# A change to a kernel

A Trainium2 kernel in Tile. Each change is traced through the code before it is run; then its result is given, and at the end why.

## The inputs

From the reference program:

~~~python
D_MODEL = 1024
BATCH = 1
SEQ = 512
DEPTH = 2
MEM_LEN = 256
D_FF = 2816
CONV_CH = 256
CONV_W = 31
SC_CH = 256
SC_W = 3
N_HEADS = 8
HEAD_DIM = 64
ATT_W = N_HEADS * HEAD_DIM
IDX_HEADS = 4
IDX_DIM = 64
TOPK_MAX = 256
Q_BLOCK = 128
ROPE_THETA = 10000.0
XA_HEADS = 4
XA_DIM = D_MODEL // XA_HEADS
MIX_W = CONV_CH + SC_CH + ATT_W
SPLIT_SIZES = (CONV_CH, CONV_CH,
               SC_CH, SC_CH, SC_CH,
               ATT_W, ATT_W, ATT_W,
               IDX_HEADS * IDX_DIM, IDX_DIM, IDX_HEADS)
N_IN = sum(SPLIT_SIZES)
SPLIT_POINTS = tuple(int(v) for v in np.cumsum(SPLIT_SIZES)[:-1])
IDX_SCALE = (IDX_HEADS ** -0.5) * (IDX_DIM ** -0.5)
EPS = 1e-6
MLA_HEADS = 4
MLA_NOPE = 128
MLA_ROPE = 64
MLA_V = 128
MLA_Q_RANK = 384
MLA_KV_RANK = 256
MLA_ROPE_BASE = 10000.0
GLA_HEADS = 4
GLA_DK = 32
GLA_DV = 64
GLA_GATE_RANK = 16
GLA_GATE_NORM = 16.0
GLA_CHUNK = 64
RET_HEADS = 4
RET_DK = 32
RET_DV = 64
RET_CHUNK = 64
RET_ROPE_BASE = 10000.0
D_IN = sum(IN_SIZES)
def setup_inputs(seed=0):
    out = dict(first_inputs(seed))
    for name, value in second_inputs(seed + 1).items():
        if name != "x":
            out[name + "_2"] = value
    return out
def setup_inputs(seed=0):
    import zlib
    import numpy as np
    out = dict(_drawn_inputs(seed))
    spreads = {}
    factors = {'ffn1_norm': 3.982,
     'conf_ln_g': 4.667,
     'conf_ln_b': 3.669,
     'xa_norm': 8.0,
     'mem_norm': 8.0,
     'ffn2_norm': 3.561,
     'final_norm': 3.674,
     'mla_q_norm_2': 6.896,
     'mla_out_norm_2': 9.217,
     'gla_b_gate_2': 8.0,
     'gla_out_norm_2': 21.883,
     'ret_out_norm_2': 33.301,
     'ffn_norm_2': 3.228,
     'ffn_conv_b_2': 4.66,
     'final_norm_2': 21.581}
    for name, (base, spread) in spreads.items():
        noise = np.random.default_rng([zlib.crc32(name.encode()), seed]).standard_normal(out[name].shape)
        drawn = base * np.exp(spread * noise) if base else spread * noise
        out[name] = __import__('jax').numpy.asarray(drawn.astype(out[name].dtype))
    for name, factor in factors.items():
        out[name] = (out[name] * factor).astype(out[name].dtype)
    return out
~~~

## The kernel

This version passes the check below. Parts that the changes do not touch are left out, as marked.

~~~python
from contextlib import ExitStack
from fractions import Fraction
import numpy as np
import concourse.bass as bass
from concourse import mybir
F32 = mybir.dt.float32
F32R = mybir.dt.float32r
I32 = mybir.dt.int32
AF = mybir.ActivationFunctionType
ALU = mybir.AluOpType
P = 128
D, F, S, M = 1024, 2816, 512, 256
# ... lines 13 to 19 left out
LAG = 8.0
# ... lines 21 to 27 left out
def _feat(w, kt=None):
# ... lines 29 to 36 left out
def prep(inp):
# ... lines 38 to 57 left out
    for l in range(DEPTH):
        w = a["w_in"][l]
        head = np.concatenate([w[:, first], np.zeros((D, P - 68), w.dtype)], 1)
        w1.append(_feat(np.concatenate([head, w[:, order]], 1)))
        wv1.append(_tok(w[:, v], 512, 2))
# ... lines 63 to 70 left out
    cq, ckv, kr, gq, gk, gv, gl, gg, rq, rk, rv, rg = [np.arange(off[i], off[i + 1]) for i in range(12)]
    order = np.concatenate([gq, gk, rq, rk, cq, ckv, gg, rg])
# ... lines 73 to 77 left out
    for l in range(DEPTH):
        w = a["w_in_2"][l]
        head = np.concatenate([w[:, first], np.zeros((D, P - 80), w.dtype)], 1)
        w2.append(_feat(np.concatenate([head, w[:, order]], 1)))
        wv2.append(_tok(w[:, np.concatenate([gv, rv])], 512, 2))
        uq.append(_feat(a["mla_w_uq_2"][l][:, np.concatenate([nope, rope])]))
        ukv.append(_feat(a["mla_w_ukv_2"][l][:, kn]))
        uv.append(_tok(a["mla_w_ukv_2"][l][:, kn + 128], 512, 2))
    o["w_in2"], o["w_v2"] = np.stack(w2), np.stack(wv2)
    o["uq"], o["ukv"], o["uv"] = np.stack(uq), np.stack(ukv), np.stack(uv)
    o["w_out2"] = np.stack([_feat(a["w_out_2"][l]) for l in range(DEPTH)])
    o["gla_w"] = np.ascontiguousarray(a["gla_w_gate_2"])
    c = []
    for l in range(DEPTH):
        for n in ("ffn1_norm", "mix_norm", "xa_norm", "mem_norm", "ffn2_norm"):
            c.append(_cols(a[n][l]))
        for t in range(2):
            c.append(a["conf_dw"][l][:, t * P:(t + 1) * P].T)
        c += [_cols(a["conf_dw_b"][l]), _cols(a["conf_ln_g"][l]), _cols(a["conf_ln_b"][l])]
        for t in range(2):
            c.append(a["sc_dw"][l][:, t * P:(t + 1) * P].T)
    c.append(_cols(a["final_norm"]))
    for l in range(DEPTH):
        for n in ("attn_norm", "mla_q_norm", "mla_kv_norm", "mla_out_norm", "gla_b_gate", "gla_out_norm",
                  "ret_out_norm", "ffn_norm"):
            c.append(_cols(a[n + "_2"][l]))
        for t in range(FT):
            c.append(a["ffn_conv_w_2"][l][:, t * P:(t + 1) * P].T)
        c.append(_cols(a["ffn_conv_b_2"][l]))
    c.append(_cols(a["final_norm_2"]))
# ... lines 108 to 111 left out
def consts():
# ... lines 113 to 127 left out
    cm, sm = np.cos(ang), np.sin(ang) * sgn[:, None]
# ... lines 129 to 136 left out
    kd = np.exp(lg[h4][None, :] * (127.0 - r)[:, None])
    cd = np.exp(lg[h4] * 128.0)[:, None]
    bd = (h4[:, None] == (np.arange(256) // 64)[None, :]).astype(f)
    sc = 32.0 ** -0.5
    o["tab"] = np.stack([cm, sm, cr, sr]).astype(f)
    o["c2"] = np.concatenate([dt * sc, qd, kd * sc, cd, bd, half], 1).astype(f)
    lv = []
    for l in range(7):
        s = 1 << l
        i = np.arange(64)
        lv.append((r[:, None] // (2 * s) == (i // s)[None, :]) & (r[:, None] % (2 * s) < s))
    o["lv"] = np.concatenate(lv, 1).astype(np.int32)
    return o
def drain(*gens):
    for g in gens:
        for _ in g:
            pass
# ... lines 154 to 159 left out
def chain(*gens):
    for g in gens:
        yield from g
class Build:
    def __init__(self, tc, ctx, A, dbg):
        self.tc, self.nc, self.A, self.dbg = tc, tc.nc, A, dbg
        nc = tc.nc
        self.cp = ctx.enter_context(tc.tile_pool(name="cp", bufs=1))
        self.wp = ctx.enter_context(tc.tile_pool(name="wp", bufs=2))
        self.xp = ctx.enter_context(tc.tile_pool(name="xp", bufs=KT))
        self.sp = ctx.enter_context(tc.tile_pool(name="sp", bufs=2))
        self.pa = ctx.enter_context(tc.tile_pool(name="pa", bufs=4, space=bass.MemoryType.PSUM))
        self.pb = ctx.enter_context(tc.tile_pool(name="pb", bufs=3, space=bass.MemoryType.PSUM))
# ... lines 173 to 184 left out
        self.one = self.cp.tile([P, P], F32, name="one")
        nc.gpsimd.memset(self.one, 1.0)
# ... lines 187 to 192 left out
    def weave(self, lead, total, *sides, lag=LAG):
        self.done, spent = 0.0, [0.0] * len(sides)
        self.log, self.pin, self.lag = [], None, lag
        for c in lead:
            self.done += c
            self.aside = True
            for i, (g, need) in enumerate(sides):
                while g is not None and spent[i] < need * self.done / total:
                    n = next(g, None)
                    if n is None:
                        break
                    spent[i] += n
            self.aside = False
        self.log = []
    def mm(self, *a, **k):
        i = self.nc.tensor.matmul(*a, **k).ins
        if self.aside:
            self.log.append((self.done, i.name))
        elif self.log:
            while self.log and self.log[0][0] <= self.done - self.lag:
# ... lines 213 to 216 left out
    def constants2(self, pool):
        nc, A = self.nc, self.A
# ... lines 219 to 223 left out
        at = 0
        for n, w in (("dt", 512), ("qd", 128), ("kd", 128), ("cd", 1), ("bd", 256), ("half", 2)):
            setattr(self, n, k2[:, at:at + w])
            at += w
# ... lines 228 to 234 left out
    def wload(self, src, kt, cols=P):
        nc = self.nc
        n = kt * cols
        raw = self.wp.tile([P, 1024], F32, name="raw", bufs=2)
        hi = self.wp.tile([P, 1024], F32R, name="hi")
# ... lines 240 to 255 left out
    def proj(self, out, src, xs):
        kt = len(xs)
        k = 0
        while k < kt:
            c = min(8, kt - k)
            if kt - k > 8:
                c = -(-(kt - k) // -(-(kt - k) // 8))
            hi, lo = self.wload(src[:, k:k + c], c)
            for j in range(c):
                xh, xl = xs[k + j]
                self.mm3(out, hi[:, j], lo[:, j], xh, xl, k + j == 0, k + j == kt - 1)
                yield 0.65 * out.shape[-1] / S
            k += c
    def proj_tok(self, outs, src, xs, cols):
        mm = self.mm
        g, _, ks, _ = src.shape
# ... lines 272 to 283 left out
        return self.xp.tile([P, S], F32R, name="xh"), self.xp.tile([P, S], F32R, name="xl")
    def split(self, t, g=None, to=None):
        nc = self.nc
        h, l = to or self.operand()
        if g is None:
            nc.scalar.activation(h, t, AF.Copy)
            self.last = nc.vector.tensor_tensor(l, t, h.bitcast(F32), op=ALU.subtract)
        else:
            nc.scalar.activation(h, t, AF.Copy, scale=g)
            self.last = nc.vector.scalar_tensor_tensor(l, t, g, h.bitcast(F32), op0=ALU.mult, op1=ALU.subtract)
        return h, l
    def squares(self, tiles, n=S, scale=None):
        nc = self.nc
        acc = self.sp.tile([P, S], F32, name="acc")[:, :n]
        for k, t in enumerate(tiles):
            c = 1.0 if scale is None else scale[:, k:k + 1]
            if k == 0:
                nc.scalar.activation(acc, t, AF.Square, scale=c)
            else:
                sq = self.sp.tile([P, S], F32, name="sq")[:, :n]
                nc.scalar.activation(sq, t, AF.Square, scale=c)
                nc.gpsimd.tensor_tensor(acc, acc, sq, op=ALU.add)
        return acc
    def turn(self, out, hi, lo):
        self.mm(out, hi, self.identr, start=True, stop=False)
        self.mm(out, lo, self.identr, start=False, stop=True)
    def parts(self, r):
        h, l = [self.sp.tile([P, 32], F32R, name="part", bufs=4)[:, :r.shape[-1]] for _ in range(2)]
# ... lines 312 to 314 left out
    def means(self, accs, by=None):
        by = self.one[:, 0:1] if by is None else by
# ... lines 317 to 325 left out
        return self.sp.tile([P, 32], F32, name="tiny", bufs=8)[:, :n]
    def rsqrt(self, v, out):
# ... lines 328 to 330 left out
        for _ in range(3):
# ... lines 332 to 334 left out
    def rstd(self, accs, d, eps, pool=None, name="tiny", by=None):
        pm = self.means(accs, by)
        n = pm.shape[-1]
        v, r = self.tiny(n), self.tiny(n, pool, name)
        self.nc.vector.tensor_scalar(v, pm, 1.0 / d, eps, op0=ALU.mult, op1=ALU.add)
        self.rsqrt(v, r)
        return r
# ... lines 342 to 348 left out
    def wide(self, r, pool=None, name="rstd"):
        n = r.shape[-1] * P
        o = (pool or self.sp).tile([P, n], F32, name=name)
        self.nc.scalar.activation(o, self.spread(r), AF.Copy)
        return o
# ... lines 354 to 362 left out
    def attend(self, sm, jobs, cost, depth=2):
        nc = self.nc
        def first(j):
# ... lines 366 to 368 left out
            p = sm.tile([P, S], F32, name="p", bufs=depth)[:, :w]
            mx = sm.tile([P, 1], F32, name="mx", bufs=depth + 4)
            sums = sm.tile([P, 1], F32, name="sums", bufs=depth + 4)
# ... lines 372 to 374 left out
            ph = sm.tile([P, S], F32R, name="ph", bufs=depth + 1)[:, :w]
            return self.split(p, sums, to=(ph, sm.tile([P, S], F32R, name="pl", bufs=depth + 1)[:, :w]))
        def turned(i, j, p):
# ... lines 378 to 382 left out
            pT = sm.tile([P, S], F32, name="pT", bufs=2)[:, :w]
# ... lines 384 to 388 left out
        def values(j, pT):
            nkb = j["w"] // P
            for m, o in enumerate(j["outs"]()):
                for kb in range(nkb):
                    self.mm(o, j["v"](kb, m), pT[:, kb * P:(kb + 1) * P], start=kb == 0, stop=kb == nkb - 1)
            late = j["done"]()
            if late is not None:
                more.append(late)
        one, two, more = [], [], []
        def step():
            more[:] = [g for g in more if next(g, None) is not None]
            if len(two) > 0:
                values(*two.pop(0))
            if len(one) > depth or (one and i is None):
                k, j, p = one.pop(0)
                two.append((j, turned(k, j, p)))
        for i, j in enumerate(jobs):
            one.append((i, j, first(j)))
# ... lines 407 to 409 left out
        while one or two or more:
# ... lines 411 to 416 left out
    def ffn(self, xs, rs, gu, dn, conv=None, half=True, mid=None):
        nc = self.nc
        with ExitStack() as c:
# ... lines 420 to 422 left out
            for m in range(FT):
                pg, pu = self.ps(), self.ps()
                drain(self.proj(pg, gu[m, 0], xs))
                if m == 0:
                    rs = rs()
                drain(self.proj(pu, gu[m, 1], xs))
# ... lines 429 to 442 left out
                nc.scalar.activation(t1, t1, AF.Silu)
# ... lines 444 to 447 left out
                hs.append(self.split(t2, to=(h, l)))
                if mid is not None and m == 3:
                    with self.tc.issue_after(self.last.ins):
                        mid()
            for m in range(KT):
                py = self.ps()
                drain(self.proj(py, dn[m], hs))
# ... lines 455 to 458 left out
    def norm(self, g, eps=1e-6, tok=None):
        xs = [self.split(self.x[k], g[:, k:k + 1]) for k in range(KT)]
        if tok is None:
            return xs, lambda: self.wide(self.rstd([self.squares(self.x)], D, eps))
        r = self.rstd([self.squares(self.x)], D, eps, tok, "rtok")
        return xs, self.wide(r), r
    def finish(self, g, out, eps=1e-6):
        nc = self.nc
        x = self.x
        acc = self.squares(x[:-1])
# ... lines 469 to 471 left out
        for i in range(ST):
            for t in (acc, sq):
                self.mm(pm[:, i:i + 1], t[:, i * P:(i + 1) * P], self.one[:, 0:1], start=t is acc, stop=t is sq)
# ... lines 475 to 478 left out
        with self.tc.tile_pool(name="fin", bufs=1) as fp:
# ... lines 480 to 490 left out
    def two_norms(self, gf, ga, pool, eps=1e-6):
# ... lines 492 to 495 left out
        xs = [self.split(x[k], gg[:, k:k + 1]) for k in range(KT)]
        a1, a2 = [self.sp.tile([P, S], F32, name="acc") for _ in range(2)]
# ... lines 498 to 510 left out
        def late():
            r = self.wide(r1)
# ... lines 513 to 515 left out
        return xs, self.wide(rtok), rtok, late()
    def proj_group(self, src, xs, fn, g):
        kt = len(xs)
        for n in range(0, src.shape[0], g):
            hi, lo = self.wload(src[n:n + g], g * kt)
            for i in range(g):
                out = self.ps()
                for j, (xh, xl) in enumerate(xs):
                    self.mm3(out, hi[:, i * kt + j], lo[:, i * kt + j], xh, xl, j == 0, j == kt - 1)
                    yield 0.65
                fn(n + i, out)
    def add_proj(self, src, ys, k0):
        def add(m, py):
            self.nc.vector.tensor_tensor(self.x[m], py, self.x[m], op=ALU.add)
        return self.proj_group(src[:, :, k0:k0 + len(ys)], ys, add, 2)
    def trig(self):
        nc, A = self.nc, self.A
        pi = self.sp.tile([P, S], I32, name="sq")
        nc.gpsimd.dma_start(pi, A["pos"].to_broadcast([P, S]))
        r, k = [self.sp.tile([P, S], F32, name="acc") for _ in range(2)]
# ... lines 536 to 543 left out
        for i in range(6):
            u = Fraction(2) ** (-5 - 8 * i)
            q = (rest // u) * u
            parts.append(float(q))
# ... lines 548 to 575 left out
    def mem_stats(self, rp):
        nc, A = self.nc, self.A
# ... lines 578 to 587 left out
        self.mrt = self.rstd([acc], D, 1e-6, self.cp, "mrt")
        self.mrs = self.wide(self.mrt, self.cp, "mrs")
    def mixer1(self, l, g, conf, sc, gmem, rp, kvp):
        nc, A = self.nc, self.A
        dw, dwb, lng, lnb = conf
        with ExitStack() as c:
            mp = c.enter_context(self.tc.tile_pool(name="mix", bufs=1))
# ... lines 595 to 598 left out
            s4 = lambda: mp.tile([P, S], F32, name="s4", bufs=5)
            xs, rs, rtok = self.norm(g, tok=mp)
            W = A["w_in1"][l]
            cosr = mp.tile([P, S], F32, name="cosr")
            sinr = mp.tile([P, S], F32, name="sinr")
# ... lines 604 to 607 left out
            drain(self.proj(p0, W[0], xs))
            nc.vector.tensor_tensor(wr[64:96], p0[64:96], rs[64:96], op=ALU.mult)
            self.rope(tmp, p0, cosr, sinr, [ki[0:64], ki[64:128]], rows=64)
            wtok = mp.tile([P, 16], F32, name="wtok")
# ... lines 612 to 617 left out
            for t in range(2):
                pq = self.ps()
                drain(self.proj(pq, W[1 + t], xs))
                o = s4()
                self.rope(tmp, pq, cosr, sinr, [o])
                qi.append(o)
            sco = [None]
            for b in range(1, 4):
                w = (b + 1) * P
                sb = mp.tile([P, w], F32, name=f"sco{b}")
# ... lines 628 to 642 left out
                sco.append(sb)
            def topk(*blocks):
                for b in blocks:
                    m8 = mp.tile([P, 8], F32, name=f"m8{b}")
                    for _ in range(TOPK // 8):
# ... lines 648 to 652 left out
            for t in range(2):
                pv, pg = self.ps(), self.ps()
                drain(self.proj(pv, W[3 + t], xs))
                drain(self.proj(pg, W[5 + t], xs))
                sg = tmp()
                h = mp.tile([P, S + 30], F32, name=f"ha{t}")
# ... lines 659 to 663 left out
                ha.append(h)
            ya, yb, kk, qq = [], [], [], []
            vt = [mp.tile([P, S], F32, name=f"v{t}") for t in range(4)]
            def conv():
                acc = []
                for t in range(2):
                    ya.append(s4())
                    acc.append(s4())
# ... lines 672 to 693 left out
            def heads():
                for lst, o0, nm in ((kk, 7, "k"), (qq, 11, "q")):
                    for t in range(4):
                        pp = self.ps()
                        yield from self.proj(pp, W[o0 + t], xs)
                        o = mp.tile([P, S], F32, name=f"{nm}{t}")
                        self.rope(tmp, pp, cosr, sinr, [o])
                        lst.append(o)
                pv = [self.ps() for _ in range(4)]
                yield from self.proj_tok(pv, A["w_v1"][l, 0], xs, 512)
                for t in range(4):
                    nc.scalar.activation(vt[t], pv[t], AF.Copy, scale=rtok[:, t:t + 1])
            def short():
                for t in range(2):
                    pc, ph = self.ps(), self.ps()
                    yield from self.proj(pc, W[15 + t], xs)
                    yield from self.proj(ph, W[17 + t], xs)
# ... lines 711 to 720 left out
                    yield from self.proj(pb, W[19 + t], xs)
                    bt = mp.tile([P, S], F32, name=f"bt{t}")
                    nc.vector.tensor_tensor(bt, pb, rs, op=ALU.mult)
                    nc.vector.tensor_tensor(bt, bt, cv, op=ALU.mult)
                    yb.append(bt)
            cv = conv()
            top, top3 = topk(1, 2), topk(3)
            self.weave(chain(heads(), short()), 93, (top, 24), (cv, 63), (top3, 2))
            drain(top, cv)
            c1.close()
            sm = c.enter_context(self.tc.tile_pool(name="mixs", bufs=2))
            yc = [self.operand() for _ in range(4)]
            jobs = []
            po = {}
            def job(qb, h):
# ... lines 736 to 744 left out
                def done():
                    if h % 2:
                        o = po[qb, hp]
                        self.split(o, to=(yc[hp][0][:, cs], yc[hp][1][:, cs]))
                return dict(w=w, scores=scores, scale=0.125, mask=sco[qb] if qb else self.caus[:, 384:],
                            v=lambda kb, m: vt[kb][:, h * 64:(h + 1) * 64], outs=outs, done=done)
            kT = kvp.tile([P, KT, M], F32, name="kT")
            vm = kvp.tile([P, MT, D], F32, name="vm")
            att = lambda qbs: self.attend(sm, [job(qb, h) for qb in qbs for h in range(8)], lambda j: j["w"] / P)
            def swish():
                pm = self.ps(S, "b")
                for t in range(2):
                    self.mm(pm, self.one, ya[t], start=t == 0, stop=t == 1)
                for t in range(2):
                    nc.vector.scalar_tensor_tensor(ya[t], pm, -1.0 / 256, ya[t], op0=ALU.mult, op1=ALU.add)
                sq = self.squares(ya)
                yield 3.0
                r = self.parts(self.rstd([sq], 256, 1e-5))
                yield 3.0
                r = self.spread(r)
                for t in range(2):
                    nc.vector.tensor_tensor(ya[t], ya[t], r, op=ALU.mult)
                    nc.scalar.activation(ya[t], ya[t], AF.Silu, bias=lnb[:, t:t + 1], scale=lng[:, t:t + 1])
                yab.extend(self.split(y) for y in ya + yb)
                yield 3.0
            yab = []
            att1, ln = att((0, 1, 2)), swish()
            self.weave(self.mem_kv(l, gmem, rp, mp, kT, vm), 42, (att1, 44), (ln, 20), (top3, 20))
            drain(ln, top3)
            att2 = chain(att1, att((3,)))
            self.weave(self.add_proj(A["w_out1"][l], yab, 0), 21, (att2, 36))
            drain(att2)
            for _ in self.add_proj(A["w_out1"][l], yc, 4):
                pass
        return kT, vm
    def mem_kv(self, l, g, rp, mp, kT, vm):
        nc, A = self.nc, self.A
        ms = []
        for k in range(KT):
            t = rp.tile([P, M], F32, name="mraw", bufs=1)
            nc.sync.dma_start(t, A["memT"][k * P:(k + 1) * P])
            h = mp.tile([P, M], F32R, name="mh", bufs=KT)
            lo = mp.tile([P, M], F32R, name="ml", bufs=KT)
            ms.append(self.split(t, g[:, k:k + 1], to=(h, lo)))
        for n in range(KT):
            pk = self.ps(M)
            yield from self.proj(pk, A["xa_k"][l, n], ms)
            nc.vector.tensor_tensor(kT[:, n], pk, self.mrs, op=ALU.mult)
        for n in range(2):
            pv = [self.ps() for _ in range(MT)]
            yield from self.proj_tok(pv, A["xa_v"][l, n], ms, 512)
            for t in range(MT):
                nc.scalar.activation(vm[:, t, n * 512:(n + 1) * 512], pv[t], AF.Copy, scale=self.mrt[:, t:t + 1])
    def cross(self, l, g, kT, vm):
        nc, A = self.nc, self.A
        with ExitStack() as c:
            qp = c.enter_context(self.tc.tile_pool(name="xq", bufs=1))
            tp = c.enter_context(self.tc.tile_pool(name="xt", bufs=6))
            sm = c.enter_context(self.tc.tile_pool(name="xs", bufs=2))
# ... lines 804 to 807 left out
            def queries(n0, n1):
                for n in range(n0, n1):
                    pq = self.ps()
                    yield from self.proj(pq, A["xa_q"][l, n], xs)
                    t = qp.tile([P, S], F32, name=f"xq{n}")
                    nc.vector.tensor_tensor(t, pq, rs, op=ALU.mult)
                    q.append(t)
            ys = [None] * 8
            yp = c.enter_context(self.tc.tile_pool(name="xy", bufs=1))
            def job(h, qb):
                cs = slice(qb * P, (qb + 1) * P)
                if qb == 0:
                    for m in range(2):
                        ys[2 * h + m] = (yp.tile([P, S], F32R, name=f"yh{2 * h + m}"),
                                         yp.tile([P, S], F32R, name=f"yl{2 * h + m}"))
# ... lines 823 to 826 left out
                def outs():
                    t = self.ps(256) if qb % 2 else self.po.tile([P, 512], F32, name="po")
                    po.extend([t[:, :P], t[:, P:2 * P]])
                    return po
                def done():
                    for m in range(2):
                        y = ys[2 * h + m]
                        self.split(po[m], to=(y[0][:, cs], y[1][:, cs]))
                return dict(w=M, scores=scores, scale=0.0625, mask=self.caus[:, :M],
                            v=lambda kb, m: vm[:, kb, h * 256 + m * P:h * 256 + (m + 1) * P], outs=outs, done=done)
            drain(queries(0, 2))
            att = self.attend(sm, [job(h, qb) for h in range(4) for qb in range(4)], lambda j: 1.0)
            self.weave(queries(2, 8), 31.2, (att, 11))
            self.weave(self.add_proj(A["xa_o"][l], ys[:4], 0), 21, (att, 4))
            drain(att)
            drain(self.add_proj(A["xa_o"][l], ys[4:], 4))
    def linear(self, sm, mp, at, qe, kd, vt, v0, dec, res, nm):
        nc = self.nc
        o = mp.tile([P, 2, S], F32, name="lo" + nm)
        res.append(o)
        kt = sm.tile([P, 3, P], F32, name="kt" + nm, bufs=1)
        kd(kt)
        yield 3.0
        u = sm.tile([P, 3, 256], F32, name="u" + nm, bufs=1)
        for c0, n in ((0, 2), (2, 1)):
            pu = self.ps(256 * n, "b")
            for c in range(c0, c0 + n):
                self.mm(pu[:, 256 * (c - c0):256 * (c - c0 + 1)], kt[:, c], vt[c][:, v0:v0 + 256],
                        start=True, stop=True)
            nc.vector.tensor_tensor(u[:, c0:c0 + n], pu.rearrange("p (c v) -> p c v", v=256),
                                    self.bd[:, None].to_broadcast([P, n, 256]), op=ALU.mult)
            yield 1.5
        for c in (1, 2):
            nc.vector.scalar_tensor_tensor(u[:, c], u[:, c - 1], dec(c), u[:, c], op0=ALU.mult, op1=ALU.add)
        a = yield from at(0)
        for c in range(4):
            cs = slice(c * P, (c + 1) * P)
            ahead = (yield from at(c + 1)) if c < 3 else None
            po = self.ps(2 * P, "b").rearrange("p (i t) -> p i t", t=P)
            for i in range(2):
                if c:
                    self.mm(po[:, i], u[:, c - 1, i * P:(i + 1) * P], qe[:, cs], start=True, stop=False,
                            skip_group_check=True)
                for s in range(2):
                    h = 2 * i + s
                    self.mm(po[64 * s:64 * s + 64, i], vt[c][:, v0 + 64 * h:v0 + 64 * h + 64], a[:, h],
                            start=c == 0, stop=True, skip_group_check=True)
            nc.scalar.activation(o[:, :, cs], po, AF.Copy)
            a = ahead
            yield 1.5
    def heads_out(self, ins):
        nc = self.nc
        sq = []
        for o, _, _, _, _ in ins:
            for i in range(2):
                t = self.sp.tile([P, S], F32, name="acc" if i else "sq")
                nc.scalar.activation(t, o[:, i], AF.Square)
                sq.append(t)
            yield 1.0
        rs = self.parts(self.rstd(sq, 64, 1e-6, by=self.half))
        yield 4.0
        for k, (o, g, gate, out, at) in enumerate(ins):
            for i in range(2):
                rp = self.ps(S, "b")
                rb = [self.sp.tile([P, S], F32, name="sq").bitcast(F32R) for _ in range(2)]
                for t, u in zip(rb, rs):
                    c0 = 16 * k + 8 * i
                    nc.vector.tensor_copy(t.rearrange("p (c e) -> p c e", e=64),
                                          u[:, c0:c0 + 8][:, :, None].to_broadcast([P, 8, 64]))
                yield 1.5
# ... lines 897 to 903 stand in the diff
    def mixer2(self, l, xs, rs, rtok, par, late=()):
        nc, A = self.nc, self.A
        gqn, gkvn, gmo, gb, ggo, gro = par
        ys = [None] * 8
        ch = lambda t: t.rearrange("p (c t) -> p c t", t=P)
        with ExitStack() as cx:
            op = cx.enter_context(self.tc.tile_pool(name="m2", bufs=1))
            W = A["w_in2"][l]
            lat = lambda: op.tile([P, S], F32, name="lat", bufs=10)
            kr = op.tile([P, S], F32, name="kr")
# ... lines 914 to 919 stand in the diff
                yield from self.proj(p, W[n], xs)
                fn(p, out)
                return out
            with ExitStack() as ci:
                mp = ci.enter_context(self.tc.tile_pool(name="m2i", bufs=1))
                tp = ci.enter_context(self.tc.tile_pool(name="m2t", bufs=6))
                sm = ci.enter_context(self.tc.tile_pool(name="m2s", bufs=2))
                tmp = lambda: tp.tile([P, S + 2], F32, name="t")[:, :S]
                new = lambda nm, *w: mp.tile([P, *(w or (S,))], F32, name=nm)
                def tables(i, by):
                    cos, sin = tmp(), tmp()
                    nc.sync.dma_start(cos, A["tab"][i])
                    nc.sync.dma_start(sin, A["tab"][i + 1])
                    nc.vector.tensor_tensor(cos, cos, by, op=ALU.mult)
                    nc.vector.tensor_tensor(sin, sin, by, op=ALU.mult)
                    return cos, sin
                early = new("early", 6, S)
                nc.gpsimd.memset(early[:, 2:], 0.0)
                cos, sin = tables(0, rs)
                gl = tmp()
                p0 = self.ps()
                drain(self.proj(p0, W[0], xs))
                nc.vector.tensor_tensor(gl[64:96], p0[64:96], rs[64:96], op=ALU.mult)
                self.rope(tmp, p0, cos, sin, [kr[0:64], kr[64:128]], rows=64)
                gq = get(one(1, early[:, 0], lambda p, o: nc.vector.scalar_tensor_tensor(
                    o, p, 32.0 ** -0.5, rs, op0=ALU.mult, op1=ALU.mult)))
                wg = new("wg", P)
                nc.sync.dma_start(wg[64:80], A["gla_w"][l])
                pz = self.ps(S, "b")
                self.mm(pz, wg[64:80], gl[64:80], start=True, stop=True)
                z, e = tmp(), tmp()
                nc.vector.tensor_scalar(z, pz, gb, None, op0=ALU.add)
                nc.vector.scalar_tensor_tensor(e, z, -1.0, z, op0=ALU.mult, op1=ALU.min)
                nc.scalar.activation(e, e, AF.Exp)
                nc.scalar.activation(e, e, AF.Ln, bias=self.one[:, 0:1])
                nc.vector.scalar_tensor_tensor(z, z, 0.0, e, op0=ALU.min, op1=ALU.subtract)
                b = new("b")
                for c in range(4):
                    cs = slice(c * P, (c + 1) * P)
                    nc.vector.tensor_tensor_scan(b[:, cs], self.one, z[:, cs], 0.0, op0=ALU.mult, op1=ALU.add)
                gk = get(one(2, early[:, 1], mul))
                lq4 = [early[:, i:i + 2].rearrange("p a (c h t) -> p (a c) h t", c=2, h=4) for i in (2, 4)]
# ... lines 962 to 968 stand in the diff
                    for t in range(2):
                        ckv.append((yield from one(8 + t, lat(), mul)))
                def heads():
# ... lines 972 to 994 stand in the diff
                    def query(t, p):
                        if t == 3:
                            trig.extend(tables(0, rq1))
                        o = lat()
                        if t < 4:
                            nc.vector.tensor_tensor(o, p, rq1, op=ALU.mult)
                            qn.append(o)
                        else:
                            self.rope(tmp, p, *trig, [o])
                            qr.append(o)
                    def key(t, p):
                        o = lat()
                        nc.vector.tensor_tensor(o, p, rkv, op=ALU.mult)
                        kn.append(o)
                    yield from self.proj_group(A["uq"][l], qs, query, 2)
                    rkv = self.wide(rkt)
                    yield from self.proj_group(A["ukv"][l], kvs, key, 4)
                    pv = [self.ps() for _ in range(4)]
                    yield from self.proj_tok(pv, A["uv"][l, 0], kvs, 512)
                    for t in range(4):
                        nc.scalar.activation(mv[t], pv[t], AF.Copy, scale=rkt[:, t:t + 1])
                def retention():
                    nc.gpsimd.tensor_tensor(ch(rqd), ch(rq), self.qd[:, None].to_broadcast([P, 4, P]), op=ALU.mult)
                    def at(c):
                        cs = slice(c * P, (c + 1) * P)
                        a = tmp()
                        for h in range(4):
                            hs = slice(32 * h, 32 * h + 32)
                            pt = self.ps(P, "b")
                            self.mm(pt, rk[hs, cs], rq[hs, cs], start=True, stop=True)
                            nc.vector.tensor_tensor(a[:, h * P:(h + 1) * P], pt, self.dt[:, h * P:(h + 1) * P],
                                                    op=ALU.mult)
                            yield 0.4
                        return ch(a)
                    def kd(t):
                        pt = self.ps(3 * P, "b").rearrange("p (c t) -> p c t", t=P)
# ... lines 1031 to 1037 stand in the diff
                def gated():
                    qk = tmp()
                    nc.gpsimd.tensor_tensor(qk, gq, gk, op=ALU.mult)
                    def ready(lv):
                        s = 1 << lv
                        nb = S // (2 * s)
                        two = lambda t: t.rearrange("p (n t) -> p n t", t=2 * s)
                        d = tmp()
                        lo_, hi_ = two(b)[:, :, :s], two(b)[:, :, s:]
                        cm = two(b)[:, :, s - 1:s].to_broadcast([P, nb, s])
                        nc.vector.tensor_tensor(two(d)[:, :, :s], cm, lo_, op=ALU.subtract)
                        nc.vector.tensor_tensor(two(d)[:, :, s:], hi_, cm, op=ALU.subtract)
                        nc.scalar.activation(d, d, AF.Exp, scale=0.0625)
                        lk, lq = tmp(), lq4[lv % 2]
                        for h in range(4):
                            hs = slice(32 * h, 32 * h + 32)
                            r4 = lambda t: t[hs].rearrange("p (c n t) -> p c n t", c=4, t=2 * s)[:, :, :, s:]
                            nc.gpsimd.tensor_tensor(lq[hs, :, h].rearrange("p c (n t) -> p c n t", t=s), r4(gq),
# ... lines 1056 to 1064 left out
                    ad = sm.tile([P, 16], F32, name="ad")
# ... lines 1066 to 1071 left out
                    for lv in range(7):
                        s = 1 << lv
                        if lv < 6:
                            lks.append(ready(lv + 1))
                        mk = self.lv[:, None, 64 * lv:64 * lv + 64].to_broadcast([P, 4, 64])
                        for c in range(4):
                            cs = slice(c * P, (c + 1) * P)
                            pt = self.ps(256, "b")
                            self.mm(pt, lks[lv][:, cs], lq4[lv % 2][:, c].rearrange("p h t -> p (h t)"),
# ... lines 1081 to 1083 left out
                                mk.rearrange("p h (n t) -> p h n t", t=s),
                                pt.rearrange("p (h n t) -> p h n t", h=4, t=s))
                            yield 1.0
                    ex, dl = tmp(), tmp()
                    nc.scalar.activation(ex, b, AF.Exp, scale=0.0625)
                    nc.vector.tensor_copy(ends, ch(ex)[:, :, P - 1])
                    nc.gpsimd.tensor_tensor(gqd, gq, ex, op=ALU.mult)
                    nc.vector.tensor_tensor(ch(dl), ch(b)[:, :, P - 1:].to_broadcast([P, 4, P]), ch(b),
                                            op=ALU.subtract)
                    nc.scalar.activation(dl, dl, AF.Exp, scale=0.0625)
                    nc.gpsimd.tensor_tensor(kdl, gk, dl, op=ALU.mult)
                def gated_out():
                    def at(c):
                        return al[:, :, c]
                        yield
                    def kd(t):
                        pt = self.ps(3 * P, "b").rearrange("p (c t) -> p c t", t=P)
# ... lines 1101 to 1118 stand in the diff
                sq = self.squares([o])
                yield 1
                r = self.parts(self.rstd([sq], 128, 1e-6))
                yield 1
                r = self.spread(r)
                nc.vector.tensor_tensor(o, o, r, op=ALU.mult)
                ys[h] = self.split(o, gmo[:, h:h + 1])
            def job(h, qb):
                r0 = 64 * (h % 2)
                w = (qb + 1) * P
                cs = slice(qb * P, w)
                po = []
                def scores(ps):
                    self.mm(ps, qn[h][:, cs], kn[h][:, :w], start=True, stop=False, skip_group_check=True)
                    self.mm(ps, qr[h // 2][r0:r0 + 64, cs], kr[r0:r0 + 64, :w], start=False, stop=True,
                                     skip_group_check=True)
                def outs():
                    po.append(self.ps(P))
                    return po
                def done():
                    if qb == 0:
                        os[h] = sm.tile([P, S], F32, name="o")
                    o = os[h]
                    nc.scalar.activation(o[:, cs], po[0], AF.Copy)
                    if qb == 3:
                        return norm(h, o)
# ... lines 1145 to 1151 stand in the diff
    nc = tc.nc
    with ExitStack() as ctx:
        B = Build(tc, ctx, A, dbg)
        x = B.x
        c1 = ExitStack()
        rp = c1.enter_context(tc.tile_pool(name="rope", bufs=1))
        B.cos = rp.tile([P, S], F32, name="cos")
        B.sin = rp.tile([P, S], F32, name="sin")
        def tables():
            B.constants()
            B.trig()
            B.mem_stats(rp)
        for l in range(DEPTH):
            g1, gm, gx, gmem, g2 = [B.take(8) for _ in range(5)]
            dw, dwb, lng, lnb, sc = B.take(62), B.take(2), B.take(2), B.take(2), B.take(6)
            xs, rs = B.norm(g1)
            B.ffn(xs, rs, A["ffn1_gu"][l], A["ffn1_d"][l], mid=tables if l == 0 else None)
            B.probe(f"a{l}", x)
            with tc.tile_pool(name="kv", bufs=1) as kvp:
# ... lines 1171 to 1175 left out
            if l == DEPTH - 1:
                c1.close()
                B.constants2(ctx.enter_context(tc.tile_pool(name="c2", bufs=1)))
# ... lines 1179 to 1181 left out
        for l in range(DEPTH):
            ga, gqn, gkvn, gmo, gb, ggo, gro, gn = [B.take(n) for n in (8, 3, 2, 4, 1, 2, 2, 8)]
            cw, cb = B.take(66), B.take(22)
            late = iter(())
            if l == 0:
                xs, rs, rtok, late = B.two_norms(gf, ga, B.c2)
            else:
                xs, rs, rtok = B.norm(ga, tok=B.c2)
            B.mixer2(l, xs, rs, rtok, (gqn, gkvn, gmo, gb, ggo, gro), late)
# ... lines 1191 to 1196 left out
def kernel(**inputs):
    import concourse.bacc as _bacc
    import concourse.tile as _tile
    from concourse.bass_utils import run_bass_kernel_spmd as _run
    arrays = {f"in_{n}_dram": np.ascontiguousarray(v) for n, v in prep(inputs).items()}
    nc = _bacc.Bacc("TRN2", target_bir_lowering=False, num_devices=1)
    A = {n[3:-5]: nc.dram_tensor(n, v.shape, mybir.dt.from_np(v.dtype), kind="ExternalInput").ap()
         for n, v in arrays.items()}
# ... lines 1205 to 1209 left out
~~~

## The check

Each version is built for the chip and then run in the instruction-level simulator with its race detector on. The run must end, and the outputs must be finite and agree with the reference within bounds. A version can fail by a data race, a semaphore race, a deadlock, NaN or inf, wrong values, a read of memory that it has not written, or a refusal by the build. The simulator fills memory that was never written with NaN and refuses most reads of bytes that still belong to an earlier tile. Tile gives a tile its slot at its first write; tiles of one tag take their slots in the order in which the code first writes them, while other ready work may be reordered; a deadlock over slots is found when the kernel is built.

## Change 1, to the kernel above

~~~diff
--- before.py
+++ after.py
@@ -897,7 +897,7 @@
                 for c in range(ST):
                     self.turn(rp[:, c * P:(c + 1) * P], *[t[:, c * P:(c + 1) * P] for t in rb])
                 nc.vector.tensor_tensor(o[:, i], o[:, i], rp, op=ALU.mult)
-                nc.vector.scalar_tensor_tensor(o[:, i], o[:, i], g[:, i:i + 1], gate[:, i], op0=ALU.mult,
+                nc.vector.scalar_tensor_tensor(o[:, i], o[:, i], g[:, i:i + 1], gate()[:, i], op0=ALU.mult,
                                                op1=ALU.mult)
                 out[at + i] = self.split(o[:, i])
                 yield 0.5
@@ -914,6 +914,7 @@
             m4 = op.tile([P, 4, S], F32, name="m4")
             mv = [m4[:, t] for t in range(4)]
             qn, qr, kn = [], [], []
+            gate, ro, go = {}, [], []
             mul = lambda p, o: nc.vector.tensor_tensor(o, p, rs, op=ALU.mult)
             def one(n, out, fn):
                 p = self.ps()
@@ -962,7 +963,7 @@
                 tr = new("tri", 3, S)
                 rq, rk, rqd = tr[:, 0], tr[:, 1], tr[:, 2]
                 vt = [new(f"v{t}") for t in range(4)]
-                cq, ckv, gate, low_rank = [], [], {}, []
+                cq, ckv = [], []
                 def low():
                     for t in range(3):
                         cq.append((yield from one(5 + t, lat(), mul)))
@@ -972,23 +973,15 @@
                     cosr, sinr = tables(2, rs)
                     for n, o in ((3, rq), (4, rk)):
                         yield from one(n, o, lambda p, o: self.rope(tmp, p, cosr, sinr, [o]))
+                def values():
                     pv = [self.ps() for _ in range(4)]
                     yield from self.proj_tok(pv, A["w_v2"][l, 0], xs, 512)
                     for t in range(4):
                         nc.scalar.activation(vt[t], pv[t], AF.Copy, scale=rtok[:, t:t + 1])
-                def gates():
-                    for i in (1, 0):
-                        gt = new(f"gate{i}", 2, S)
-                        for t in range(2):
-                            yield from one(10 + 2 * i + t, gt[:, t], mul)
-                            if i and t:
-                                rkt = self.rstd([akv], 256, 1e-6, sm, "rkt")
-                                rq1 = self.wide(self.rstd([aq], 384, 1e-6))
-                                low_rank.extend((rkt, rq1))
-                        nc.scalar.activation(gt, gt, AF.Silu)
-                        gate[i] = gt
                 def up():
-                    rkt, rq1 = low_rank
+                    aq, akv = self.squares(cq), self.squares(ckv)
+                    rkt = self.rstd([akv], 256, 1e-6, sm, "rkt")
+                    rq1 = self.wide(self.rstd([aq], 384, 1e-6))
                     qs = [self.split(cq[t], gqn[:, t:t + 1]) for t in range(3)]
                     kvs = [self.split(ckv[t], gkvn[:, t:t + 1]) for t in range(2)]
                     trig = []
@@ -1031,7 +1024,7 @@
                         for c in range(3):
                             self.mm(pt[:, c], rk[:, c * P:(c + 1) * P], self.ident, start=True, stop=True)
                         nc.vector.tensor_tensor(t, pt, self.kd[:, None].to_broadcast([P, 3, P]), op=ALU.mult)
-                    yield from self.linear(sm, mp, at, rqd, kd, vt, 256, lambda c: self.cd, ro, "r")
+                    yield from self.linear(sm, op, at, rqd, kd, vt, 256, lambda c: self.cd, ro, "r")
                 al = new("al", 4, 4, P)
                 gs = new("gs", 2, S)
                 gqd, kdl, ends = gs[:, 0], gs[:, 1], new("ends", 4)
@@ -1101,18 +1094,14 @@
                         for c in range(3):
                             self.mm(pt[:, c], kdl[:, c * P:(c + 1) * P], self.ident, start=True, stop=True)
                         nc.scalar.activation(t, pt, AF.Copy)
-                    yield from self.linear(sm, mp, at, gqd, kd, vt, 0, lambda c: ends[:, c:c + 1], go, "g")
-                ro, go = [], []
+                    yield from self.linear(sm, op, at, gqd, kd, vt, 0, lambda c: ends[:, c:c + 1], go, "g")
                 levels, ret, gla = gated(), retention(), gated_out()
-                self.weave(heads(), 31, (levels, 23))
-                self.weave(low(), 26, (levels, 17), (ret, 16), (late, 9))
+                self.weave(heads(), 10.5, (levels, 9))
+                self.weave(low(), 26, (levels, 17), (late, 9))
+                self.weave(values(), 20.5, (levels, 14), (ret, 8))
                 drain(levels, late)
-                aq, akv = self.squares(cq), self.squares(ckv)
-                self.weave(gates(), 21, (ret, 2), (gla, 12))
+                self.weave(up(), 23, (ret, 10), (gla, 12))
                 drain(ret, gla)
-                side = self.heads_out([(ro[0], gro, gate[1], ys, 6), (go[0], ggo, gate[0], ys, 4)])
-                self.weave(up(), 23, (side, 14))
-                drain(side)
             sm = cx.enter_context(self.tc.tile_pool(name="m2a", bufs=2))
             os = {}
             def norm(h, o):
@@ -1145,7 +1134,17 @@
                 return dict(w=w, scores=scores, scale=192.0 ** -0.5, mask=self.caus[:, 384 - P * qb:],
                             v=lambda kb, m: mv[kb][:, h * P:(h + 1) * P], outs=outs, done=done)
             att = self.attend(sm, [job(h, qb) for h in range(4) for qb in range(4)], lambda j: j["w"] / P, 3)
-            self.weave(self.add_proj(A["w_out2"][l], ys[4:], 4), 21, (att, 64), lag=0.0)
+            def gates():
+                for i in (1, 0):
+                    gt = op.tile([P, 2, S], F32, name=f"gate{i}")
+                    for t in range(2):
+                        yield from one(10 + 2 * i + t, gt[:, t], mul)
+                    nc.scalar.activation(gt, gt, AF.Silu)
+                    gate[i] = gt
+            side = self.heads_out([(ro[0], gro, lambda: gate[1], ys, 6), (go[0], ggo, lambda: gate[0], ys, 4)])
+            self.weave(gates(), 21, (att, 30), (side, 10))
+            drain(side)
+            self.weave(self.add_proj(A["w_out2"][l], ys[4:], 4), 21, (att, 34), lag=0.0)
             drain(att)
             drain(self.add_proj(A["w_out2"][l], ys[0:4], 0))
 def body(tc, A, out, dbg=None):
~~~

### Trace

**1. The diff, hunk by hunk.**
- `heads_out`: `gate[:, i]` becomes `gate()[:, i]`, read when the statement runs.
- `mixer2` head: `gate, ro, go = {}, [], []` is set beside `m4`.
- The inner block loses those names and `low_rank`.
- `values()` is split off from `heads()`. `gates()` leaves the block. `up()` now computes `aq, akv, rkt, rq1` itself (tags `acc`, `sq`, `tiny`, `rkt`, `rstd`).
- Both `linear` calls take `op` instead of `mp` for tags `lor` and `log`, 4 KiB each.
- The weaves are reordered: heads, low, values, then up with `ret` and `gla`.
- After the block closes, `gates()` with tags `gate1` and `gate0` in `op` is woven with `att` and `side`. It projects from `xs` with `W[10..13]`. `add_proj` on `ys[4:]` follows.

**2. Deferred gate: is `gate[1]` present when first read?** `heads_out` yields 1.0, 1.0, 4.0, 1.5 and only then runs the multiply. That resume needs 7.5 < 10 * done / 21, so done > 15.75. In `gates()`, i=1 makes two projections of 8 matmul steps at 0.65, that is 10.4 in all, and `gate[1] = gt` runs on the pull after the sixteenth yield. It exists by 15.75. For k=1, spent stands at 7.5 + 0.5 + 1.5 + 0.5 = 10.0, and that value is below 10 * done / 21 only past done = 21, while the lead ends at 20.8. The rest therefore runs in `drain(side)`, after `gate[0] = gt`. Both lookups find their key, on the line `gate[i] = gt`.

**3. `ro[0]` and `go[0]`.** They are indexed when the `side` tuple is built. `linear` does `res.append(o)` at its first trip, and `drain(ret, gla)` comes before. The tiles are in `op`, which closes with `cx`, so they outlive `mp`. `linear` writes both through `o[:, :, cs]` for c = 0..3, covering all 512 columns.

**4. `vt` before its readers.** `values()` is the lead and `ret` a side with need 8 over 20.5. Could `ret` read `vt` in Python order before `values()` writes it? `linear` calls `kd(kt)`, yields 3.0, then issues the first matmul with `vt[c]` when spent is 3.0, which needs done > 7.7. `values()` writes `vt` only after `proj_tok` ends. Its yields are in omitted lines; the budget of 20.5 suggests the writes come at the end. Before that point, however, `retention()` runs a `gpsimd` multiply and enters `linear`: spent is 0 at the first call, 3.0 after it, and the second call, at done > 7.7, issues `self.mm(pu..., kt[:, c], vt[c][:, 256:512])`. This mm is traced before `nc.scalar.activation(vt[t], ...)`. In the earlier ordering `ret` began with `low()`, after `heads()` had finished `vt`. Here the `vt[c]` tiles have no write at that trace point, so the read has no producer to wait for. This is a real concern, and it is firm if `proj_tok` yields more than 7.7 before ending; its total should approximate 4 outputs by 8 k-tiles at 0.65, that is 20.8, close to the stated 20.5.

**5. Does `proj_tok` really yield through the weave?** The lines are left out, but the caller uses `yield from`, and the old heads weave had total 31 against 10.5 now for two projections (2 * 5.2 = 10.4). The difference, 20.5, is about what `values()` spends. So done passes 7.7 well before the activations. The first pull of `ret` happens at the first lead step, the second past 7.7. The matmul on unwritten `vt` is thus traced early. A read of a tile that has no slot yet is either an error of the builder or a read of unwritten memory.

**6. `xs` across the new order.** `norm` and `two_norms` build `xs` with `self.split(...)` and no `to`, so each of the 8 comes from `self.operand()`, which is `self.xp` tags `xh` and `xl`, and that pool has `bufs=KT` = 8. All eight slots of each tag are held by `xs[0..7]`.
- `up()` runs `qs = [self.split(cq[t], ...)]` for 3 and `kvs` for 2, again with no `to`. These are tiles 9 to 13 of each tag and need the slots of `xs[0..4]`.
- Before the change the last use of `xs` was `gates()`, which preceded `up()`. Now `gates()` follows `up()`, and `one(10 + 2 * i + t, ...)` runs `self.proj(p, W[n], xs)`, reading `xs[0..7]` four more times.

**7. Can the scheduler run the gate matmuls first?** A tile's release depends on all its accessors, so `xs[0]` is not freed until the gate matmuls finish, and `qs[0]` cannot be written before that. The gate matmuls need `hi` from `wload`: `self.wp`, whose default is `bufs=2`. Tiles of one tag are first written in code order. `up()` asks for `hi` three times in `proj_group(A["uq"][l], qs, query, 2)` (6 blocks, 2 at a time), then for `ukv` and `uv`. The third `hi` needs the first one's release, which needs its matmuls, whose moving operands are `qs`. So:
- `qs[0]` waits for the slot of `xs[0]`;
- that release waits for the gate matmuls;
- those wait for `hi` tiles behind `up()`'s third;
- that one waits for matmuls that read `qs[0]`.

The cycle closes on every schedule, in both layers.

**8. Weighing step 4 against this.** Whether tracing an unwritten `vt` is refused depends on where `proj_tok` yields. A recheck of `retention()` corrects step 4: `u` and the `vt` read sit behind `kd(kt)` and `yield 3.0`, and the weave grants `ret` 8 * done / 20.5, so spent 3.0 is exceeded at done 7.69, as said. It stands only if the omitted body spreads its yields; they are not printed.

**9. Remaining places, briefly.** `one`, `mul` and `W` live in the outer scope, so `gates()` resolves them. `acc` has 2 slots, and `squares(cq)` and `squares(ckv)` take both, read by the two `rstd` calls. Space: 16 KiB moves from `mp` to `op`, so the inner phase is unchanged; in the attention phase `m2i` and `m2t` are gone, which frees more. `gt[:, t]` is written for t = 0, 1 before Silu. Operand kinds do not change.

**10. Forecast.** Two faults are in view. The slot cycle of `xh`/`xl` against `hi` rests on printed lines, holds on every schedule, and would be met when slots are assigned in the build. The early `vt` read hangs partly on omitted yields and ranks second. The version is expected to fail with a deadlock over slots.

Verdict before the run: it deadlocks (chance of passing: 4 in 100).

### Result

The version deadlocked.

~~~text
DeadlockException: Deadlock detected!
Tile xh_18745 (needed by I-18747, InstActivation from kernel.py::292) is waiting for a slot of tag 'xh' (without tag= or offset=, a tile's tag is its name) of pool 'xp' (bufs=8); all of that tag's slots are held by xh_17787, xh_17791, xh_17795, xh_17799, xh_17803, xh_17807, xh_17811, xh_17815.
Tile hi_18866 (needed by I-18869, InstActivation from kernel.py::247) is waiting for a slot of tag 'hi' (without tag= or offset=, a tile's tag is its name) of pool 'wp' (bufs=2); all of that tag's slots are held by hi_18766, hi_18815.
Tile raw_19019 (needed by I-19022, InstDMACopy from kernel.py::243) is waiting for a slot of tag 'raw' (without tag= or offset=, a tile's tag is its name) of pool 'wp' (bufs=2); all of that tag's slots are held by raw_18865, raw_18944.
Tile pb_18973 (needed by I-18974, InstMatmult from kernel.py::208) is waiting for a slot of tag 'pb' (without tag= or offset=, a tile's tag is its name) of pool 'pb' (bufs=3); all of that tag's slots are held by pb_18934, pb_18958, pb_18967.
Tile rstd_18929 (needed by I-18943, InstActivation from kernel.py::352) is waiting for a slot of tag 'rstd' (without tag= or offset=, a tile's tag is its name) of pool 'sp' (bufs=2); all of that tag's slots are held by rstd_17890, rstd_18730.
If the tiles on a line above must be live at the same time, raise bufs= for their tag or give some of them another tag.
  line 1205, in kernel: with _tile.TileContext(nc, schedule_with_timeline_sim=True) as tc:
~~~

## Trying a fix

Steps 6 and 7 found this fault: `xh_18745` is a tile of `up()`'s splits, the eight held `xh` are `xs`, and the two held `hi` close the cycle. Moving `gates()` set it off. Head splits of `ys[h]` during `gates()` wait likewise. Step 4's early `vt` read is mended too.

~~~diff
--- before.py
+++ after.py
@@ -983,6 +983,8 @@
                     rkt = self.rstd([akv], 256, 1e-6, sm, "rkt")
                     rq1 = self.wide(self.rstd([aq], 384, 1e-6))
-                    qs = [self.split(cq[t], gqn[:, t:t + 1]) for t in range(3)]
-                    kvs = [self.split(ckv[t], gkvn[:, t:t + 1]) for t in range(2)]
+                    ql = mp.tile([P, 6, S], F32R, name="early")
+                    kl = [op.tile([P, 2, S], F32R, name=f"gate{t}") for t in range(2)]
+                    qs = [self.split(cq[t], gqn[:, t:t + 1], to=(ql[:, 2 * t], ql[:, 2 * t + 1])) for t in range(3)]
+                    kvs = [self.split(ckv[t], gkvn[:, t:t + 1], to=(kl[t][:, 0], kl[t][:, 1])) for t in range(2)]
                     trig = []
                     def query(t, p):
@@ -1098,6 +1100,6 @@
                 levels, ret, gla = gated(), retention(), gated_out()
                 self.weave(heads(), 10.5, (levels, 9))
-                self.weave(low(), 26, (levels, 17), (late, 9))
-                self.weave(values(), 20.5, (levels, 14), (ret, 8))
+                self.weave(values(), 20.5, (levels, 14))
+                self.weave(low(), 26, (levels, 17), (ret, 8), (late, 9))
                 drain(levels, late)
                 self.weave(up(), 23, (ret, 10), (gla, 12))
@@ -1112,5 +1114,7 @@
                 r = self.spread(r)
                 nc.vector.tensor_tensor(o, o, r, op=ALU.mult)
-                ys[h] = self.split(o, gmo[:, h:h + 1])
+                yh = sm.tile([P, S], F32R, name=f"yh{h}", bufs=1)
+                yl = sm.tile([P, S], F32R, name=f"yl{h}", bufs=1)
+                ys[h] = self.split(o, gmo[:, h:h + 1], to=(yh, yl))
             def job(h, qb):
                 r0 = 64 * (h % 2)
~~~

The operands of `up()` take the dead `early` bytes and the still unused `gate0` and `gate1` bytes, so the inner phase needs no more space. The heads' `ys` add 16 KiB to `m2a`, where about 60 KiB of inner pools have closed. `vt` is traced as written before `ret` starts. The late `ys[6]` and `ys[7]` splits come after the last gate projection has its slots. The main risk is the `t` tag, shared by `up()` and `ret`, and left-out lines. Chance of passing: 76 in 100.

The patched version passed the check.

The run confirms that the slot cycle is gone and that the reused bytes and the added 16 KiB fit; the patched version was not run on a chip. It does not test alone the hunks for `ys[h]` and for the weave order, and the latter rests on left-out yields of `proj_tok`. The patch cures the fault. It gives up `ret` beside `values()`, and the first write of each real gate tile now waits for `kvs`' readers.

## Why change 1 failed

A tile gives up its slot only after its last access, read or write, in the whole traced program, and tiles of one tag are first written in code order; the first follows from the release rule in step 7, the second from the check's description. Before the change, `gates()` was traced ahead of `up()`, so nothing that `up()` had to produce stood before the last readers of `xs`, and the slots came free.

On a chip. The build stops while the instructions are being ordered, so no program exists and nothing reaches a chip.

The trace in hindsight. The forecast was right. Steps 6 and 7 decided it, and they hold: eight `xs` pairs held, five new splits, three `hi` requests for `uq` against two slots.

Step 8 says that it corrects step 4, but it reaches the same threshold and changes nothing in it. Step 4's early `vt` read stays open. The deadlock came first, and the patched version traces `values()` to its end before `ret` starts, so no run tried the read alone. Step 9 formed no total for the attention phase; the patched version puts a further 16 KiB there and passes, so space was not a fault.

To carry over. When a projection is moved behind other work, check whether that work takes slots of the tag that holds the projection's operands, and whether its matmuls, once blocked, can hold every slot of another tag that the projection also needs, here the weights' `hi`.
